# A change to a kernel

A Trainium2 kernel in Tile. Each change is traced through the code before it is run; then its result is given, and at the end why.

## The inputs

From the reference program:

~~~python
D_MODEL = 1024
BATCH = 1
SEQ = 512
DEPTH = 1
CHUNK = 64
QBLK = 128
N_MIXERS = 4
N_MEM = 256
ATT_HEADS = 16
ATT_HD = D_MODEL // ATT_HEADS
ML_HEADS = 4
ML_DK = D_MODEL // 2 // ML_HEADS
ML_DV = D_MODEL // ML_HEADS
GLA_HEADS = 4
GLA_DK = D_MODEL // 2 // GLA_HEADS
GLA_DV = D_MODEL // GLA_HEADS
GLA_RANK = 16
GLA_TAU = 16.0
XA_HEADS = 4
XA_HD = D_MODEL // XA_HEADS
D_FF = 2816
CONV_W = 3
DN_ALPHA = (2.0 * DEPTH) ** 0.25
DN_BETA = (8.0 * DEPTH) ** -0.25
LN_EPS = 1e-5
RMS_EPS = 1e-6
FOX_F_BIAS = 2.0
ML_F_BIAS = 3.0
SB_IN = 3 * D_MODEL
FOX_IN = 3 * D_MODEL + ATT_HEADS
ML_WIDTHS = [ML_HEADS * ML_DK, ML_HEADS * ML_DK, ML_HEADS * ML_DV, ML_HEADS * ML_DV, ML_HEADS, ML_HEADS]
GLA_WIDTHS = [GLA_HEADS * GLA_DK, GLA_HEADS * GLA_DK, GLA_HEADS * GLA_DV, GLA_HEADS * GLA_DV, GLA_RANK]
F32 = jnp.float32
DEPTH_2 = 2
N_A = DEPTH_2 // 2
N_B = DEPTH_2 - N_A
EPS = 1e-6
D_FF_2 = ((8 * D_MODEL + 3 * 256 - 1) // (3 * 256)) * 256
SSM_EXPAND = 2
CONV_W_2 = 4
def setup_inputs(seed=0):
    out = dict(first_inputs(seed))
    for name, value in second_inputs(seed + 1).items():
        if name != "x":
            out[name + "_2"] = value
    return out
def setup_inputs(seed=0):
    import zlib
    import numpy as np
    out = dict(_drawn_inputs(seed))
    spreads = {}
    factors = {'ffn_conv_b': 3.667, 'cmp_pos_k_2': 7.18}
    for name, (base, spread) in spreads.items():
        noise = np.random.default_rng([zlib.crc32(name.encode()), seed]).standard_normal(out[name].shape)
        drawn = base * np.exp(spread * noise) if base else spread * noise
        out[name] = __import__('jax').numpy.asarray(drawn.astype(out[name].dtype))
    for name, factor in factors.items():
        out[name] = (out[name] * factor).astype(out[name].dtype)
    return out
~~~

## The kernel

This version passes the check below. Parts that the changes do not touch are left out, as marked.

~~~python
import math
from contextlib import ExitStack
import numpy as np
import concourse.bass as bass
import concourse.tile as tile
from concourse import mybir
from concourse.masks import make_identity
from concourse._compat import with_exitstack
F32 = mybir.dt.float32
FR = mybir.dt.float32r
BF = mybir.dt.bfloat16
AF = mybir.ActivationFunctionType
ALU = mybir.AluOpType
AX = mybir.AxisListType
P = 128
T = 512
D = 1024
NT = 4
NK = 8
ALPHA = 2.0 ** 0.25
LN_EPS = 1e-5
RMS_EPS = 1e-6
NEG = -1e30
STAG = 5
NL = 4
NRAW, NWH = 4, 6
FFN_GROUPS = (6, 8, 8)
NFF = 22
MOD_ORDER = (0, 1, 2, 3, 4, 5, 12, 13, 6, 7, 8, 9, 10, 11)
COLS = {}
def _col_layout():
    at = 0
    for name, n in (("ln_g", 24), ("ln_b", 24), ("ffn_conv", 132), ("ffn_conv_b", 44),
                    ("npre_mix", 16), ("npre_ffn", 16), ("npost_mix", 16), ("npost_ffn", 16),
                    ("kv_norm", 8), ("mod_b", 96), ("kv_mod_b", 16),
                    ("ssm_conv", 96), ("ssm_conv_b", 24), ("ssm_norm", 16), ("ssm_d", 16)):
        COLS[name] = (at, n)
        at += n
    return at
NCOLS = _col_layout()
class Stream:
    def __init__(self, nc, pool, plan, raw_bufs, hl_bufs, ahead):
        self.nc, self.pool, self.plan = nc, pool, plan
        self.rb, self.hb, self.ahead = raw_bufs, hl_bufs, ahead
        self.at = 0
        self.n_dma = 0
        self.n_split = 0
        self.raw = {}
        self.hl = {}
        self.hook = None
    def _dma(self, i):
        name, ap, w = self.plan[i]
        t = self.pool.tile([P, 1024], F32, name=f"raw{i}", tag="raw", bufs=NRAW)
        self.nc.sync.dma_start(t[:, :w], ap)
        self.raw[i] = t
    def _split(self, i):
        w = self.plan[i][2]
        t = self.raw.pop(i)
        h = self.pool.tile([P, 1024], FR, name=f"wh{i}", tag="wh", bufs=self.hb)
        l = self.pool.tile([P, 1024], FR, name=f"wl{i}", tag="wl", bufs=self.hb)
        self.nc.scalar.copy(h[:, :w], t[:, :w])
        self.nc.vector.tensor_sub(l[:, :w], t[:, :w], h[:, :w].bitcast(F32))
        self.hl[i] = (h, l)
    def fill(self, upto):
        upto = min(upto, len(self.plan) - 1)
        while self.n_split <= upto:
            while self.n_dma <= self.n_split:
                self._dma(self.n_dma)
                self.n_dma += 1
            self._split(self.n_split)
            self.n_split += 1
    def group(self, names, aheads):
        at = self.at
        return [self.take(n, a, at) for n, a in zip(names, aheads)]
    def take(self, name, ahead=None, oldest=None):
        i = self.at
        assert self.plan[i][0] == name, (self.plan[i][0], name)
        self.fill(i + (self.ahead if ahead is None else ahead))
        self.at += 1
        oldest = i if oldest is None else oldest
        while self.n_dma < min(self.n_split + self.rb, len(self.plan)):
            self._dma(self.n_dma)
            self.n_dma += 1
        if self.hook and i == oldest:
            self.hook(i)
        return self.hl.pop(i)
def run_gens(*gens):
    live = [[g, float(next(g)), 0.0] for g in gens]
    stuck = set()
    while live:
# ... lines 91 to 99 left out
        if c is None:
            stuck.add(id(e))
        else:
            e[2] += c
            stuck.clear()
def rev(ap, lo, hi):
    a = ap[:, hi - 1:hi]
    return bass.AP(tensor=a.tensor, offset=a.offset, ap=[list(a.ap[0]), [-1, hi - lo]])
@with_exitstack
def kernel_body(ctx: ExitStack, tc: tile.TileContext, ins, out, dbg=None):
# ... lines 110 to 112 left out
    V, S, G = nc.vector, nc.scalar, nc.gpsimd
    cp = ctx.enter_context(tc.tile_pool(name="cp", bufs=1))
    wp = ctx.enter_context(tc.tile_pool(name="wp", bufs=1))
    bp = ctx.enter_context(tc.tile_pool(name="bp", bufs=1))
    sp = ctx.enter_context(tc.tile_pool(name="sp", bufs=4))
    pp = ctx.enter_context(tc.tile_pool(name="pp", bufs=8, space=bass.MemoryType.PSUM))
    ctx.enter_context(tc.manual_schedule())
    NG, NS = 17, 16
    uid = [0]
    def nm(s):
        uid[0] += 1
        return f"{s}_{uid[0]}"
    def gt(shape=(P, 1024), dt=F32, name="g"):
        return bp.tile(list(shape), dt, name=nm(name), tag="g", bufs=NG)
    def st(shape=(P, 512), dt=F32, name="s"):
        return bp.tile(list(shape), dt, name=nm(name), tag="s", bufs=NS)
    def bank(name="b"):
        return pp.tile([P, 512], F32, name=nm(name), tag="b", bufs=8)
    def small(w, name, bufs=3):
        return sp.tile([P, w], F32, name=nm(name), tag=name, bufs=bufs)
    def xt_pair():
        h = bp.tile([P, NK, T], FR, name=nm("xTh"), tag="xTh", bufs=1)
        l = bp.tile([P, NK, T], FR, name=nm("xTl"), tag="xTl", bufs=1)
        return h, l
    def f(ap):
        return ap.bitcast(F32)
    ident = cp.tile([P, P], F32, name="ident")
    make_identity(nc, ident)
    identb = cp.tile([P, P], BF, name="identb")
    V.tensor_copy(identb, ident)
    sbmask = cp.tile([P, P], BF, name="sbmask")
# ... lines 144 to 146 left out
    mhalf = cp.tile([P, 1], F32, name="mhalf")
    G.memset(mhalf, -0.5)
    onesr = cp.tile([P, P], FR, name="onesr")
# ... lines 150 to 153 left out
    dtb = cp.tile([32, 2], F32, name="dtb")
    nc.scalar.dma_start(dtb, ins["dtp"])
    sel = cp.tile([64, 32], F32, name="sel")
    nc.scalar.dma_start(sel, ins["sel"])
    cmaskb = cp.tile([P, P], BF, name="cmaskb")
# ... lines 159 to 161 left out
    cols = cp.tile([P, NCOLS], F32, name="cols")
    nc.scalar.dma_start(cols, ins["cols"])
    def col(name, i, n=1):
        at = COLS[name][0] + i
        return cols[:, at:at + n]
    plan = []
    def add(name, key, w=1024):
        ap = ins[key]
        return [(name, ap[i], w) for i in range(ap.shape[0])]
# ... lines 171 to 176 left out
    plan += add("xaq", "w_xaq") + add("mv", "w_mv") + add("xao", "w_xao")
    def plan_ffn(up, down, tag):
        u, d = add(tag + "u", up), add(tag + "d", down)
        j0 = 0
        for n in FFN_GROUPS:
            for j in range(j0, j0 + n):
                plan.extend([u[j], u[NFF + j]])
            for h in range(2):
                plan.extend(d[h * 11 + j0 // 2: h * 11 + (j0 + n) // 2])
            j0 += n
    plan_ffn("w_f1u", "w_f1d", "f1")
    w_ssm = {k: add("ssm" + k, "w_ssm" + k, 256 if k == "dt" else 1024) for k in ("dt", "z", "x", "B", "C")}
    plan += [w_ssm["B"][0], w_ssm["dt"][0], w_ssm["C"][0]] + w_ssm["x"][:4]
    for g in range(4):
        plan += w_ssm["z"][4 * g:4 * g + 4]
# ... lines 192 to 196 left out
    plan += add("wkv", "w_kv") + add("cmp", "w_cmp") + nsaq[:4] + add("nsag", "w_nsag", 384) + nsaq[4:]
    plan += add("nsao", "w_nsao")
    plan_ffn("w_f3u", "w_f3d", "f3")
    ws = Stream(nc, wp, plan, NRAW, NWH, 2)
    def mm3(o, lh, ll, rh, rl, start, stop):
        mm(o, lh, rl, start=start, stop=False)
        mm(o, lh, rh, start=False, stop=False)
        mm(o, ll, rh, start=False, stop=stop)
    def split(psrc, h, l, scale=None):
        if scale is None:
            S.copy(h, psrc)
            V.tensor_sub(l, psrc, f(h))
        else:
            S.mul(h, psrc, scale)
            V.scalar_tensor_tensor(l, psrc, scale, f(h), ALU.mult, ALU.subtract)
    def ws_unit(b, u, x, c0, c1):
        h, l = u
        for k in range(NK):
            sl = slice(k * P, (k + 1) * P)
            mm3(b[:, c0:c1], h[:, sl], l[:, sl], x[0][:, k, c0:c1], x[1][:, k, c0:c1],
                k == 0, k == NK - 1)
    def staggered(names, unit, evac, rest):
        us = ws.group(names, [0] * len(names))
        bs = [bank() for _ in us]
        rest = list(rest)
        for q in range(len(us) + 1):
            while rest and rest[0][0] <= q:
                rest.pop(0)[1]()
                if not rest:
                    ws.fill(ws.at + 1)
            if q < len(us):
                unit[q](us[q], bs[q], (0, 256))
        for q, (u, b) in enumerate(zip(us, bs)):
            unit[q](u, b, (256, 512))
            evac(q, b)
            yield 5.2 if q else 10.4
    def ws_stage(name, n, x, evac, stag=0, tail=None):
        yield n * 5.2
        if stag:
            yield from staggered([name] * stag, [lambda u, b, c: ws_unit(b, u, x, *c)] * stag, evac, tail)
        for q in range(stag, n):
            u = ws.take(name)
            b = bank()
            ws_unit(b, u, x, 0, 512)
            evac(q, b)
            yield 5.2
    def drive(gen):
        for _ in gen:
            pass
    def ts_mm(b, u, kk, kt, t, start, stop):
        h, l = u
        sl = slice(t * P, (t + 1) * P)
        mm3(b, kt[0][:, sl], kt[1][:, sl], h[:, kk * 512:(kk + 1) * 512],
            l[:, kk * 512:(kk + 1) * 512], start, stop)
    def run_stages(stages, t):
        for lag, what in stages:
            if 0 <= t - lag < NT:
                what(t - lag)
    def tails(stages, *places):
        return [(q, lambda t=NT + i: run_stages(stages, t)) for i, q in enumerate(places)]
    def down(name, kts, half0, half1, stages=(), last=True, final=False, nl=NL):
        n = len(kts) // 2
        yield n * 10.4
        nl = min(nl, 2 * n) if last else 0
        units = [(hf, u) for hf in range(2) for u in range(n)]
        bs = [None, None]
        def one(hf, u, w, t):
            for kk in range(2):
                ts_mm(bs[hf][t], w, kk, kts[2 * u + kk], t, u == 0 and kk == 0, u == n - 1 and kk == 1)
        for hf, u in units[:2 * n - nl]:
            if u == 0:
                bs[hf] = [bank() for _ in range(NT)]
            while kts[2 * u] is None or kts[2 * u + 1] is None:
                yield None
            w = ws.take(name)
            for t in range(NT):
                one(hf, u, w, t)
                if u == 0 and hf:
                    half0(t, bs[0][t])
                if t % 2:
                    yield 2.6
        rest = units[2 * n - nl:]
        while any(k is None for k in kts):
            yield None
        if nl:
            wl = ws.group([name] * nl, [0] * (nl - 1) + [NWH - nl])
            for hf in range(2):
                bs[hf] = bs[hf] or [bank() for _ in range(NT)]
        early = 0
        for t in range(NT):
            for (hf, u), w in zip(rest, wl if nl else ()):
                one(hf, u, w, t)
                if nl > n and (hf, u) == (0, n - 1):
                    half0(t, bs[0][t])
            if nl == n:
                while early < (NT if final else t + 1):
                    half0(early, bs[0][early])
                    early += 1
            late = stages
            if last and t == NT - 1:
                late = [s for s in stages if s[0] < 2]
                run_stages([s for s in stages if s[0] > 1], t)
                ws.fill(ws.at + 2)
            half1(t, bs[1][t])
            run_stages(late, t)
            if nl:
                yield 1.3 * nl
    def to_xT(src, t, x, ga, gb):
        sl = slice(t * P, (t + 1) * P)
        x32 = gt((P, NK, P), name="x32")
        bs = [bank() for _ in range(2)]
        for k in range(NK):
            nc.tensor.transpose(bs[k // 4][:, k % 4 * P:(k % 4 + 1) * P], src[:, k * P:(k + 1) * P], ident)
        for i in range(4):
            S.activation(x32[:, i, :], bs[0][:, i * P:(i + 1) * P], AF.Identity, bias=gb(i), scale=ga(i))
        for i in range(4):
            V.tensor_scalar(x32[:, 4 + i, :], bs[1][:, i * P:(i + 1) * P], ga(4 + i), gb(4 + i), ALU.mult, ALU.add)
        for q in range(2):
            ks = slice(4 * q, 4 * q + 4)
            S.copy(x[0][:, ks, sl], x32[:, ks, :])
            V.tensor_sub(x[1][:, ks, sl], x32[:, ks, :], f(x[0][:, ks, sl]))
    def rstd(var, eps, name="rs"):
        ve = small(1, "ve")
        V.tensor_scalar(ve, var, eps, None, ALU.add)
        r = small(1, name)
        G.tensor_tensor(r, ve, mhalf, ALU.pow)
        return r
    def rstd_sum(ss):
        ve = small(1, "ve")
        V.tensor_scalar(ve, ss, 1.0 / D, RMS_EPS, ALU.mult, ALU.add)
        r = small(1, "rs")
        G.tensor_tensor(r, ve, mhalf, ALU.pow)
        return r
    h = [None] * NT
    hsp = tc.dram_tile([T, D], F32, name="hsp")
    modc = cp.tile([P, 112], F32, name="modc")
    modp = [None]
    crow = cp.tile([P, D], F32, name="crow")
    class Mods:
        def __init__(self):
            self.order = [(8 * i + j, k) for i in MOD_ORDER for j in range(8) for k in range(2)]
            self.at, self.loaded, self.limit = 0, 0, 0
            self.raw = []
        def start(self):
            src = ins["c"]
            nc.scalar.dma_start(crow, bass.AP(tensor=src.tensor, offset=src.offset, ap=[[0, P], [1, D]]))
        def _load(self, upto):
            while self.loaded < min(upto, len(self.order)):
                r = st(name="mraw")
                nc.scalar.dma_start(r, ins["w_mod"][self.order[self.loaded]])
                self.raw.append(r)
                self.loaded += 1
        def step(self, n=1):
            for _ in range(n):
                self._step()
        def _step(self):
# ... lines 353 to 364 left out
            if self.at % 16 == 1:
                modp[0] = sp.tile([P, 8, 2], F32, name=nm("modp"), tag="modp", bufs=2)
# ... lines 367 to 369 left out
            if self.at % 16 == 0:
                i -= 7
                bias = col("mod_b", i, 8) if i < 96 else col("kv_mod_b", i - 96, 8)
                m = modc[:, i:i + 8]
                V.tensor_add(m, modp[0][:, :, 0], modp[0][:, :, 1])
                V.tensor_add(m, m, bias)
        def until(self, idx):
            self.limit = (MOD_ORDER.index(idx) + 1) * 16
        def finish(self):
            while self.at < self.limit:
                self._step()
    mods = Mods()
    def diag_prep(cl, n):
        gh = sp.tile([P, n], FR, name=nm("gh"), tag="gh", bufs=2)
        gl = small(n, "gl", bufs=2)
        V.tensor_copy(gh, cl)
        V.tensor_sub(gl, cl, f(gh))
        ds = []
        for src in (f(gh), gl):
            d = st((P, n, P), FR, name="dg")
            V.tensor_tensor(d, ident.unsqueeze(1).to_broadcast([P, n, P]),
                            src.unsqueeze(2).to_broadcast([P, n, P]), ALU.mult)
            ds.append(d)
        return ds
    def diag_rows(ds):
        b = bank()
        for q, d in enumerate(ds):
            mm(b, onesr, d.rearrange("p a b -> p (a b)"), start=q == 0, stop=q == 1)
        return b
    def gate_row(gate, npost):
        name, idx = npost
        gc = small(8, "gc", bufs=2)
        V.tensor_mul(gc, modc[:, gate * 8:gate * 8 + 8], col(name, idx * 8, 8))
        gp = gt(name="gp")
        for hf in range(2):
            ds = diag_prep(gc[:, hf * 4:hf * 4 + 4], 4)
            yield gp
            S.copy(gp[:, hf * 512:(hf + 1) * 512], diag_rows(ds))
        yield gp
    rows = {}
    def row(key, i):
        t = gt(name="row")
        src = ins[key]
        nc.scalar.dma_start(t, bass.AP(tensor=src.tensor, offset=src.offset + i * D, ap=[[0, P], [1, D]]))
        return t
    stats = {}
    def ln_half(t, b, hf):
        sl = slice(hf * 512, (hf + 1) * 512)
        V.scalar_tensor_tensor(h[t][:, sl], h[t][:, sl], ALPHA, b, ALU.mult, ALU.add)
        if hf == 0:
            stats[t] = small(12, "bst", bufs=5)
        V.bn_stats(stats[t][:, hf * 6:(hf + 1) * 6], h[t][:, sl])
    def ln_stat(t):
        mv = small(2, "mv")
        V.bn_aggr(mv, stats.pop(t))
        stats[t] = mv, rstd(mv[:, 1:2], LN_EPS)
    def ln_norm(t, cut=512):
        mv, r = stats.pop(t)
        xh = gt(name="xh")
        nmr = small(1, "nmr")
        V.scalar_tensor_tensor(nmr, mv[:, 0:1], -1.0, r, ALU.mult, ALU.mult)
        S.activation(xh[:, :cut], h[t][:, :cut], AF.Identity, bias=nmr, scale=r)
        if cut < D:
            V.tensor_scalar(xh[:, cut:], h[t][:, cut:], mv[:, 0:1], r, ALU.subtract, ALU.mult)
        return xh
    x = xt_pair()
    for q in range(4):
        r = wp.tile([P, 1024], F32, name=f"xraw{q}", tag="raw", bufs=NRAW)
# ... lines 438 to 465 left out
    SB_GRP = ((0, 1), (2,), (3,))
# ... lines 467 to 546 left out
    def mem_dma(eng):
        for q in range(2):
            r = gt((P, 4, 256), name="memraw")
            eng.dma_start(r, ins["memT"][:, 4 * q:4 * q + 4, :])
            memraw.append(r)
    def mem_split():
        memT.clear()
        for r in memraw:
            mh, ml = gt((P, 4, 256), FR, name="mh"), gt((P, 4, 256), FR, name="ml")
            S.copy(mh, r)
            V.tensor_sub(ml, r, f(mh))
            memT.append((mh, ml))
        memraw.clear()
# ... lines 560 to 594 left out
    def residual(t, src, grow, brow):
        G.tensor_tensor(h[t], src, grow, ALU.mult)
        G.tensor_tensor(h[t], h[t], brow, ALU.add)
    def ln_stage(name, kts, idx):
        rows, state = [], {"x": None}
        def half1(t, b):
            if t == 0:
                rows.extend([row("ln_g", idx), row("ln_b", idx)])
            ln_half(t, b, 1)
            ln_stat(t)
        def norm(t):
            xh[t] = ln_norm(t)
        def after(t):
            if state["x"] is None:
                state["x"] = xt_pair()
            to_xT(xh[t], t, state["x"], lambda k: col("ln_g", idx * 8 + k), lambda k: col("ln_b", idx * 8 + k))
            residual(t, xh.pop(t), *rows)
            if idx == 0:
                if "ln0" in dbg:
                    nc.sync.dma_start(dbg["ln0"][t * P:(t + 1) * P, :], h[t])
                G.dma_start(hsp[t * P:(t + 1) * P, :], h[t])
                h[t] = None
        stages = [(1, after), (0, norm)]
        return down(name, kts, lambda t, b: ln_half(t, b, 0), half1, stages), state, tails(stages, 2)
    def load_h(src):
        for t in range(NT):
            h[t] = gt(name="h")
            nc.scalar.dma_start(h[t], src[t * P:(t + 1) * P, :])
# ... lines 623 to 625 left out
        ws.hook = (lambda i: mods.step(2)) if it < 8 else None
# ... lines 627 to 647 left out
        for _, go in tail:
# ... lines 649 to 651 left out
    def xa_evac(i, b):
        o = gt((P, 2, T), FR, name="xq")
        split(b, o[:, 0, :], o[:, 1, :], scale=1.0 / 16.0)
        qT[i] = o
# ... lines 656 to 660 left out
        def trans(t, p):
            for hh in range(2):
                for m in range(2):
                    nc.tensor.transpose(tb[2 * hh + m][:, t * P:(t + 1) * P],
                                        p[:, hh, m * P:(m + 1) * P], ident)
# ... lines 666 to 695 left out
    def xa_out(hp):
        yield 5.2
        for hh in range(2):
            for dk in range(2):
                i = 4 * hp + 2 * hh + dk
                b = bank()
                for m in range(2):
                    cs = slice(i * P, (i + 1) * P)
                    mm3(b, vm[m][0][:, cs], vm[m][1][:, cs], pxT[hp, 2 * hh + m][:, 0, :],
                        pxT[hp, 2 * hh + m][:, 1, :], m == 0, m == 1)
                o = gt((P, 2, T), FR, name="xo")
                split(b, o[:, 0, :], o[:, 1, :])
                att[i] = (o[:, 0, :], o[:, 1, :])
                yield 1.3
    def seq(*gens):
        gens = list(gens)
        tot = [next(g) for g in gens]
        yield sum(tot)
        for g in gens:
            yield from g
    def q_part(n, **kw):
        base = [0]
        return ws_stage("xaq", n, x, None, **kw)
    mem_dma(G)
    drive(ws_stage("xaq", 4, x, xa_evac, stag=4, tail=tail))
    mem_split()
    run_gens(ws_stage("xaq", 4, x, lambda i, b: xa_evac(4 + i, b)), xa_scores(0))
# ... lines 723 to 730 left out
        for _, go in tail:
# ... lines 732 to 735 left out
    mods.until(5)
    ws.hook = lambda i: mods.step(2)
    def conv3(b, i):
        c = st(name="c3")
        S.activation(c, b, AF.Identity, bias=col("ffn_conv_b", i), scale=col("ffn_conv", 2 * 44 + i))
        if behind:
            behind.pop(0)()
        V.scalar_tensor_tensor(c[:, 1:], b[:, :T - 1], col("ffn_conv", 44 + i), c[:, 1:], ALU.mult, ALU.add)
        V.scalar_tensor_tensor(c[:, 2:], b[:, :T - 2], col("ffn_conv", i), c[:, 2:], ALU.mult, ALU.add)
        return c
    def ffn(tag, act, tail, amid=()):
        amid = list(amid)
        j0 = 0
        for gi, n in enumerate(FFN_GROUPS):
            held = {}
            kk = []
            def evac(i, b, j0=j0, kk=kk, held=held, gi=gi):
                j = j0 + i // 2
                o = act(j, i % 2, b, held)
                if o is not None:
                    kk.append(o)
                    if gi == 2 and amid:
                        amid.pop(0)()
            drive(ws_stage(tag + "u", 2 * n, x, evac, stag=STAG if gi == 0 else 0, tail=tail))
            yield gi, kk
            j0 += n
    behind = []
    def act1(j, which, b, held):
# ... lines 764 to 768 left out
        g = held.pop(0)
        o = gt((P, 2, T), FR, name="pT")
        def gate():
            V.tensor_mul(c, c, g)
            split(c, o[:, 0, :], o[:, 1, :])
        behind.append(gate)
        return (o[:, 0, :], o[:, 1, :])
    for gi, kk in ffn("f1", act1, tail):
        while behind:
            behind.pop(0)()
        if gi < 2:
            def part(t, b, hf, gi=gi):
                sl = slice(hf * 512, (hf + 1) * 512)
                if gi == 0:
                    V.scalar_tensor_tensor(h[t][:, sl], h[t][:, sl], ALPHA, b, ALU.mult, ALU.add)
                else:
                    V.tensor_add(h[t][:, sl], h[t][:, sl], b)
            drive(down("f1d", kk, lambda t, b: part(t, b, 0), lambda t, b: part(t, b, 1), last=False))
    last_k = kk
    grow, brow = row("ln_g", 2), row("ln_b", 2)
    def half2(t, b, hf):
        sl = slice(hf * 512, (hf + 1) * 512)
        V.tensor_add(h[t][:, sl], h[t][:, sl], b)
        if hf == 0:
            stats[t] = small(12, "bst", bufs=5)
        V.bn_stats(stats[t][:, hf * 6:(hf + 1) * 6], h[t][:, sl])
    def half2b(t, b):
        half2(t, b, 1)
        ln_stat(t)
    rr = {}
    def rms_a(t):
        xh[t] = gt(name="xh")
        ss = small(1, "ss")
        S.activation(xh[t], h[t], AF.Square, accum_out=ss)
        rr[t] = ss
    def rms_b(t):
        rr[t] = rstd_sum(rr[t])
    def rms_c(t):
        r = rr.pop(t)
        S.mul(xh[t][:, :512], h[t][:, :512], r)
        V.tensor_scalar(xh[t][:, 512:], h[t][:, 512:], r, None, ALU.mult)
    def spill(t):
        nc.scalar.dma_start(hsp[t * P:(t + 1) * P, :], h[t])
        h[t] = None
    def norm2(t):
        z = ln_norm(t)
        for eng, sl in ((G, slice(640, 1024)), (V, slice(0, 640))):
            eng.tensor_tensor(h[t][:, sl], z[:, sl], grow[:, sl], ALU.mult)
            eng.tensor_tensor(h[t][:, sl], h[t][:, sl], brow[:, sl], ALU.add)
        rms_a(t)
    def norm2c(t):
        rms_c(t)
        if "ln2" in dbg:
            nc.sync.dma_start(dbg["ln2"][t * P:(t + 1) * P, :], h[t])
        spill(t)
    state = {"x": None}
    def ada(sc, sh, gname, gidx):
        a = small(8, "adaA", bufs=3)
        V.scalar_tensor_tensor(a, modc[:, sc * 8:sc * 8 + 8], 1.0, col(gname, gidx * 8, 8), ALU.add, ALU.mult)
        return (lambda k: a[:, k:k + 1]), (lambda k: modc[:, sh * 8 + k:sh * 8 + k + 1])
    ws.hook = None
    mods.finish()
    aA, aB = ada(1, 0, "npre_mix", 0)
    def after2(t):
        if state["x"] is None:
            state["x"] = xt_pair()
        to_xT(xh.pop(t), t, state["x"], aA, aB)
    acsr = st((72, T), FR, name="acsr")
    chk = st(name="chk")
    nc.scalar.dma_start(chk[64:72], ins["chunk"])
    G.tensor_copy(acsr[64:72, :], chk[64:72])
    stages = [(1, rms_b), (2, after2), (1, norm2c), (0, norm2)]
    drive(down("f1d", last_k, lambda t, b: half2(t, b, 0), half2b, stages))
    tail = tails(stages, 1, 4)
    x = state["x"]
    if "ln2" in dbg:
        return
    dcols = st((P, 3, NT, 32), name="dcols")
    dtc, tlc, dec = (dcols[:, q] for q in range(3))
    acsd = tc.dram_tile([64, T], F32, name="acsd")
    dts = {}
    def dt_steps():
        yield 1.0
        r = slice(0, 32)
        b = dts.pop("b")
        xb, u, w, dt_, d = (st(name=n) for n in ("dx", "du", "dw", "dt", "dd"))
        S.activation(xb[r], b[r], AF.Identity, bias=dtb[:, 0:1])
        S.activation(u[r], xb[r], AF.Abs)
        S.activation(u[r], u[r], AF.Exp, scale=-1.0)
        an = small(1, "an", 1)
        S.activation(an[r], dtb[:, 1:2], AF.Exp)
        V.tensor_scalar(w[r], u[r], 1.0, None, ALU.add)
        yield 0.1
        S.activation(dt_[r], w[r], AF.Ln)
        V.scalar_tensor_tensor(d[r], w[r], 1.0, u[r], ALU.subtract, ALU.subtract)
        V.reciprocal(w[r], w[r])
        V.tensor_mul(d[r], d[r], w[r])
        V.tensor_sub(dt_[r], dt_[r], d[r])
        V.scalar_tensor_tensor(dt_[r], xb[r], 0.0, dt_[r], ALU.max, ALU.add)
        yield 0.1
        acs, tl = u, d
        V.tensor_scalar(w[r], dt_[r], an[r], -1.0, ALU.mult, ALU.mult)
        el = small(4, "el", 1)
# ... lines 872 to 892 left out
        b3 = bank()
        mm(b3[:, :P], onesf[:32, :], dg[r, :P], start=True, stop=True)
        V.tensor_copy(dec, b3[:, :P].rearrange("p (c j) -> p c j", c=NT))
        yield 0.7
    def conv4(b, i, c):
        S.activation(c, b, AF.Identity, bias=col("ssm_conv_b", i), scale=col("ssm_conv", 72 + i))
        for k in range(1, 4):
            V.scalar_tensor_tensor(c[:, k:], b[:, :T - k], col("ssm_conv", (3 - k) * 24 + i), c[:, k:],
                                   ALU.mult, ALU.add)
        silu()
        raw_c.append(c)
    raw_c = []
    def silu():
        if raw_c:
            c = raw_c.pop()
            S.activation(c, c, AF.Silu)
    xs, Bn, Cn, yst, sz = {}, {}, {}, {}, {}
    def in_evac(kind, i, b):
        if kind == "dt":
            dts["b"] = b
        elif kind == "B":
# ... lines 914 to 918 left out
        elif kind == "z":
            sz[i] = st(name="sz")
            S.activation(sz[i], b, AF.Silu)
            silu()
        else:
            if i % 2 == 0:
                xs[i // 2] = gt((P, 2, T), name="xs")
            conv4(b, i, xs[i // 2][:, i % 2, :])
    def in_unit(u, b, c0, c1, m=P):
        for k in range(NK):
            sl = slice(k * m, (k + 1) * m)
            mm3(b[:m, c0:c1], u[0][:, sl], u[1][:, sl], x[0][:, k, c0:c1], x[1][:, k, c0:c1], k == 0, k == NK - 1)
    def in_dense(seq_):
        yield 5.2 * len(seq_)
        for kind, i in seq_:
            u = ws.take("ssm" + kind)
            b = bank()
            in_unit(u, b, 0, T)
            in_evac(kind, i, b)
            yield 5.2
    class Group:
        def __init__(self, g):
            self.g, self.hs = g, slice(g * 8, g * 8 + 8)
            self.S, self.xt, self.m, self.eb = [], {}, {}, {}
        def P(self):
            g, hs = self.g, self.hs
            self.selh = selh = gt((72, 8, P), FR, name="selh")
            S.copy(selh[0:64], sel[:, hs].unsqueeze(2).to_broadcast([64, 8, P]))
            for q in range(2):
# ... lines 948 to 957 left out
            for c in range(NT):
                cs = slice(c * P, (c + 1) * P)
                mm(b[:, cs], Bn[g][:, cs], Cn[g][:, cs], start=True, stop=True)
            Bn.pop(g)
            S.copy(self.CB, b)
            self.sel2 = st((64, 8, 64), FR, name="sel2")
            S.copy(self.sel2, sel[:, hs].unsqueeze(2).to_broadcast([64, 8, 64]))
            self.xdt = []
# ... lines 966 to 981 left out
        def St(self, c):
            b = bank()
            mm(b, self.B[:, c * P:(c + 1) * P], self.xt.pop(c), start=True, stop=True)
            s = st(name="S")
            if c == 0:
                S.copy(s, b)
            else:
                V.tensor_tensor(s.rearrange("p (j e) -> p j e", j=8),
                                self.S[-1].rearrange("p (j e) -> p j e", j=8),
                                dec[:, c, self.hs].unsqueeze(2).to_broadcast([P, 8, 64]), ALU.mult)
                V.tensor_add(s, s, b)
            self.S.append(s)
        def A(self, j):
# ... lines 995 to 1001 left out
            b = bank()
            mm(b, self.sel2[:, 2 * j:2 * j + 2, :].rearrange("p a b -> p (a b)"), acsr[0:64, :], start=True, stop=True)
            eb = self.eb[j] = st(name="eb")
            S.activation(eb, b, AF.Exp)
            V.tensor_tensor(m, m, self.CB.unsqueeze(1).to_broadcast([P, 2, T]), ALU.mult)
        def Y(self, j):
# ... lines 1008 to 1011 left out
            for hh in range(2):
                for c in range(NT):
                    cs = slice(c * P, (c + 1) * P)
                    mm(yb[hh * 64:hh * 64 + 64, cs], self.xdt[c][:, j * P + hh * 64:j * P + hh * 64 + 64],
                       m[:, hh, cs], start=True, stop=True)
            for c in range(1, NT):
                cs = slice(c * P, (c + 1) * P)
                mm(ib[:, cs], self.S[c - 1][:, j * P:(j + 1) * P], Cn[g][:, cs], start=True, stop=True)
            if j % 2 == 0:
                yst[jj // 2] = gt((P, 2, T), name="y")
# ... lines 1022 to 1026 left out
            if j == 0:
                self.sq = st(name="sacc")
                S.activation(self.sq, y, AF.Square)
            else:
                S.activation(eb, y, AF.Square)
                G.tensor_tensor(self.sq, self.sq, eb, ALU.add)
            if j == 3:
                Cn.pop(g)
        def F(self):
            b = bank()
            for c in range(NT):
                mm(b[:, c:c + 1], self.sq[:, c * P:(c + 1) * P], onesf[:, 0:1], start=True, stop=True)
            gr, self.rg = small(4, "gr"), small(4, "rg")
            V.tensor_scalar(gr, b[:, 0:4], 1.0 / 512.0, RMS_EPS, ALU.mult, ALU.add)
            G.tensor_tensor(self.rg, gr, mhalf.to_broadcast([P, 4]), ALU.pow)
        def N0(self):
            self.ds = diag_prep(self.rg, 4)
        def N(self):
            rb = diag_rows(self.ds)
            for j in range(4):
                jj = 4 * self.g + j
                y = yst[jj // 2][:, j % 2, :]
                V.scalar_tensor_tensor(y, y, col("ssm_norm", jj), rb, ALU.mult, ALU.mult)
            xs.pop(2 * self.g), xs.pop(2 * self.g + 1)
    first = [("B", 0), ("dt", 0), ("C", 0), ("x", 0)]
    dtg = dt_steps()
    def first_evac(q, b):
        in_evac(*first[q], b)
        if q == 1:
            next(dtg)
            next(dtg)
    drive(staggered(["ssm" + k for k, _ in first],
                    [lambda u, b, c, m=32 if k == "dt" else P: in_unit(u, b, *c, m) for k, _ in first],
                    first_evac, tail))
    for i in range(1, 4):
        drive(in_dense([("x", i)]))
        if i < 3:
            next(dtg)
    kts = [None] * 16
    def keep(i):
        y = yst[i // 2][:, i % 2, :]
        if i < 8:
            hi, lo = xy[0][:, i, :], xy[1][:, i, :]
        else:
            o = gt((P, 2, T), FR, name="yT")
            hi, lo = o[:, 0, :], o[:, 1, :]
        S.copy(hi, y)
        V.tensor_sub(lo, y, f(hi))
        kts[i] = (hi, lo)
        if i % 2:
            yst.pop(i // 2)
    def dense_units(g):
        z = [("z", 4 * g + j) for j in range(4)]
        if g < 3:
            return z + [("B", g + 1), ("C", g + 1)] + [("x", 4 * g + 4 + j) for j in range(4)]
        return z
    Gr = [Group(g) for g in range(4)]
    def scan_steps(g):
        q = Gr[g]
        return [
            [q.P] + ([lambda: next(dtg)] if g == 0 else []),
            [lambda: q.X(0), lambda: q.X(1)],
            [lambda: q.X(2), lambda: q.St(0), lambda: q.A(0)],
# ... lines 1090 to 1097 left out
    def post_stage(name, kts, gp, ypart, ab, final=None, done=None):
        yg, s0, r1 = {}, {}, {}
        state = {"x": None}
        def half(t, b, hf):
            sl = slice(hf * 512, (hf + 1) * 512)
            if ypart is None:
                y, src = st(name="yg"), b
            else:
                y = src = ypart[t, hf]
                V.tensor_add(y, y, b)
            ss = small(1, "ss0", bufs=10)
            j = st(name="junk")
            S.activation(j, src, AF.Square, accum_out=ss)
            V.tensor_mul(y, src, gp[:, sl])
            yg[t, hf], s0[t, hf] = y, ss
        def half1(t, b):
            half(t, b, 1)
            ss = small(1, "ss")
            V.tensor_tensor(ss, s0.pop((t, 0)), s0.pop((t, 1)), ALU.add)
            r1[t] = rstd_sum(ss)
        def add(t):
            r = r1.pop(t)
            for hf in range(2):
                sl = slice(hf * 512, (hf + 1) * 512)
                V.scalar_tensor_tensor(h[t][:, sl], yg.pop((t, hf)), r, h[t][:, sl], ALU.mult, ALU.add)
            if final is None:
                rms_a(t)
            else:
                final(t)
        def scale(t):
            rms_c(t)
            if done is not None:
                done(t)
        def turn(t):
            if callable(ab):
                ab(t, xh.pop(t))
                return
            if state["x"] is None:
                state["x"] = xt_pair()
            to_xT(xh.pop(t), t, state["x"], *ab)
        stages = [(0, add)] if final else [(1, rms_b), (2, turn), (1, scale), (0, add)]
        return (down(name, kts, lambda t, b: half(t, b, 0), half1, stages, final=bool(final)), state,
                tails(stages, 1, 4))
    gpg, gps = gate_row(2, ("npost_mix", 0)), []
    for g in range(4):
        steps = scan_steps(g)
        if g:
            q = Gr[g - 1]
            steps[1] = [q.F] + steps[1]
            steps[2] = [q.N0] + steps[2]
            steps[3] = [q.N] + steps[3]
        if g == 3:
            steps[0] += [lambda: next(gpg)]
            steps[1] += [lambda: next(gpg)]
            steps[2] += [lambda: gps.append(next(gpg))]
        for u, todo in zip(dense_units(g), steps):
            drive(in_dense([u]))
            for go in todo:
                go()
    xy = xt_pair()
    gen, pst, tail = post_stage("ssmo", kts, gps[0], None, ada(4, 3, "npre_ffn", 0))
    next(gen)
    q = Gr[3]
    for i in range(4):
        keep(i)
    rest = [steps[4], steps[5], steps[6], steps[7], steps[8], [q.F, q.N0], [q.N]]
    for u in range(6):
        for i in (2 * u + 4, 2 * u + 5):
            if i < 12:
                keep(i)
        for _ in range(2):
            next(gen)
# ... lines 1170 to 1173 left out
    mods.until(11)
    ws.hook = lambda i: mods.step(2)
    for i in range(12, 16):
        keep(i)
    for t in range(NT):
        h[t] = gt(name="h")
        G.dma_start(h[t], hsp[t * P:(t + 1) * P, :])
    drive(gen)
    x = pst["x"]
    kts = None
    if "xm0" in dbg:
        for _, go in tail:
# ... lines 1186 to 1189 left out
    def act2(j, which, b, held):
        if which == 0:
            c = st(name="sa")
            S.activation(c, b, AF.Silu)
            held[0] = c
            return None
        c = held.pop(0)
        V.tensor_mul(c, c, b)
        o = gt((P, 2, T), FR, name="pT")
        split(c, o[:, 0, :], o[:, 1, :])
        return (o[:, 0, :], o[:, 1, :])
    def ffn2(tag, gate, npost, tail, ab, final=None, done=None):
        yp, rows = {}, gate_row(gate, npost)
        gps = []
        for gi, kk in ffn(tag, act2, tail, [lambda: gps.append(next(rows))] * 3):
            if gi == 2:
                break
            def part(t, b, hf, gi=gi):
                if gi == 0:
                    yp[t, hf] = st(name="yp")
                    S.copy(yp[t, hf], b)
                else:
                    V.tensor_add(yp[t, hf], yp[t, hf], b)
            drive(down(tag + "d", kk, lambda t, b: part(t, b, 0), lambda t, b: part(t, b, 1), last=False))
        gen, pst, rest = post_stage(tag + "d", kk, gps[0], yp, ab, final, done)
        drive(gen)
        return pst["x"], rest
    xr = [None] * NT
    def to_raw(src, t):
        xr[t] = gt((P, NK, P), name="xr")
        for q in range(2):
            b = bank()
            for i in range(4):
                k = 4 * q + i
                nc.tensor.transpose(b[:, i * P:(i + 1) * P], src[:, k * P:(k + 1) * P], ident)
            S.copy(xr[t][:, 4 * q:4 * q + 4, :], b.rearrange("p (k t) -> p k t", k=4))
    def affine(t, dst, tmp, ga, gb):
        sl = slice(t * P, (t + 1) * P)
        for k in range(NK):
            if k % 4 < 2:
                S.activation(tmp[:, k, :], xr[t][:, k, :], AF.Identity, bias=gb(k), scale=ga(k))
            else:
                V.tensor_scalar(tmp[:, k, :], xr[t][:, k, :], ga(k), gb(k), ALU.mult, ALU.add)
            if k % 4 == 3:
                ks = slice(k - 3, k + 1)
                S.copy(dst[0][:, ks, sl], tmp[:, ks, :])
                V.tensor_sub(dst[1][:, ks, sl], tmp[:, ks, :], f(dst[0][:, ks, sl]))
    state = {"x": None}
    def kv_after(t, src):
        if state["x"] is None:
            state["x"] = xt_pair()
            state["ab"] = ada(13, 12, "kv_norm", 0)
        to_raw(src, t)
        tmp = gt((P, NK, P), name="x32")
        affine(t, state["x"], tmp, *state["ab"])
    def spill0(t):
        if "xf0" in dbg:
            nc.sync.dma_start(dbg["xf0"][t * P:(t + 1) * P, :], h[t])
        spill(t)
    _, tail = ffn2("f2", 5, ("npost_ffn", 0), tail, kv_after, done=spill0)
    x = state["x"]
    ws.hook = None
    mods.finish()
    if "xf0" in dbg:
        return
    pe = cp.tile([P, 2, 2, 8], F32, name="pe")
# ... lines 1256 to 1260 left out
    camask = cp.tile([P, P], BF, name="camask")
# ... lines 1262 to 1264 left out
    cpmask = cp.tile([P, NT, 32], BF, name="cpmask")
# ... lines 1266 to 1287 left out
    wl, at0 = [], ws.at
# ... lines 1289 to 1301 left out
    wl = None
# ... lines 1303 to 1320 left out
    XX = {}
# ... lines 1322 to 1348 left out
    def rotary(v, n, t):
        c = rope[:, t, 0].unsqueeze(1).to_broadcast([P, n, 16])
        sn = rope[:, t, 1]
        ta = st((P, n, 16), name="ta")
        G.tensor_tensor(ta[:, :, 0:8], v[:, :, 8:16], sn[:, 0:8].unsqueeze(1).to_broadcast([P, n, 8]), ALU.mult)
        G.tensor_tensor(ta[:, :, 8:16], v[:, :, 0:8], sn[:, 8:16].unsqueeze(1).to_broadcast([P, n, 8]), ALU.mult)
        G.tensor_tensor(v[:, :, 0:16], v[:, :, 0:16], c, ALU.mult)
        G.tensor_tensor(v[:, :, 0:16], v[:, :, 0:16], ta, ALU.add)
# ... lines 1357 to 1359 left out
    KB = st((P, 2, 64), name="KB")
    G.memset(KB, 0.0)
    VB = st((P, 2, P), FR, name="VB")
# ... lines 1363 to 1382 left out
    def compress2(ty):
        b = bank()
        for q in range(2):
            nc.tensor.transpose(b[:, q * P:(q + 1) * P], hsd[ty][:, q], ident)
        hT[ty] = st((P, 2, P), name="hT")
        S.copy(hT[ty].rearrange("p a b -> p (a b)"), b[:, :256])
# ... lines 1389 to 1427 left out
    def gates_mm():
        w = ws.take("nsag")
        b = bank()
        in_unit(w, b, 0, T, 48)
        sg = st(name="sg")
        S.activation(sg[0:48], b[0:48], AF.Sigmoid)
        gb[0] = sg
    def gates_tr():
        sg = gb.pop(0)
        b = bank()
        for t in range(NT):
            nc.tensor.transpose(b[:, t * 48:(t + 1) * 48], sg[0:48, t * P:(t + 1) * P], ident[:48, :48])
        V.tensor_copy(gts, b[:, :192].rearrange("p (t j) -> p t j", t=NT))
# ... lines 1441 to 1444 left out
        def turn(t):
            b = bank()
            for pr in range(4):
                nc.tensor.transpose(b[:, pr * P:(pr + 1) * P],
                                    qt[t][:, hf * 512 + pr * P:hf * 512 + (pr + 1) * P], ident)
            qc[t] = st(name="qc")
            S.copy(qc[t], b)
            rotary(qt[t][:, hs].rearrange("p (e d) -> p e d", e=8), 8, t)
# ... lines 1453 to 1464 left out
    def cmp_scores(hf, t):
        tp, i = t // 2, t % 2
        if i == 0:
            cs_[hf, tp] = bank("cs")
            mm(cs_[hf, tp].rearrange("p (t e c) -> p t e c", t=2, e=8), identb,
               cpmask[:, 2 * tp:2 * tp + 2].unsqueeze(2).to_broadcast([P, 2, 8, 32]), start=True, stop=False)
        b, q = cs_[hf, tp], qc.pop(t)
        for pr in range(4):
            at = i * 256 + pr * 64
            mm(b[:, at:at + 64], q[:, pr * P:(pr + 1) * P], KB[:, hf], start=False, stop=i == 1 and pr == 3)
    def cmp_soft_a(hf, tp):
        b = cs_.pop((hf, tp)).rearrange("p (e c) -> p e c", e=16)
        p = pc[hf, tp] = st((P, 16, 32), name="pc")
        mx = small(16, "cmx", 2)
        V.tensor_reduce(mx, b, AX.X, ALU.max)
        V.tensor_scalar(mx, mx, -1e20, None, ALU.max)
        V.tensor_tensor(p, b, mx.unsqueeze(2).to_broadcast([P, 16, 32]), ALU.subtract)
    def cmp_exp(hf, tp):
        S.activation(pc[hf, tp], pc[hf, tp], AF.Exp)
    def cmp_soft_b(hf, tp):
        p = pc[hf, tp]
        sm = small(16, "csm", 2)
        V.tensor_reduce(sm, p, AX.X, ALU.add)
        V.tensor_scalar(sm, sm, 1e-30, None, ALU.max)
        V.reciprocal(sm, sm)
        g3 = gts[:, 2 * tp:2 * tp + 2, 24 * hf:24 * hf + 24].rearrange("p t (e b) -> p t e b", b=3)[:, :, :, 0]
        V.tensor_tensor(sm.rearrange("p (t e) -> p t e", t=2), sm.rearrange("p (t e) -> p t e", t=2), g3, ALU.mult)
        G.tensor_tensor(p, p, sm.unsqueeze(2).to_broadcast([P, 16, 32]), ALU.mult)
# ... lines 1493 to 1505 left out
    def spare(q, name):
        return wp.tile([P, 2, T], FR, name=nm(name), tag=("wh", "wl", "raw")[q], bufs=(NWH, NWH, NRAW)[q])
    Qs, sc, pt, nx, px, ob = {}, {}, {}, {}, {}, {}
    kts = [None] * 8
# ... lines 1510 to 1524 left out
    A_GRP = ((3,), (0, 2), (1,))
    def at_s(it, q):
        pr, hh, br = it
        K = Kx[br, 2 * (pr // 4) + hh]
        qs = Qs[pr][:, hh]
        b = sbank[q]
        at = 0
# ... lines 1532 to 1539 left out
    def at_m(it, q):
        if q == 0:
            nx[it] = small(4, "amx", 4)
        at = 0
        for i in A_GRP[q]:
            w = (i + 1) * P
            V.tensor_reduce(nx[it][:, i:i + 1], sbank[q][:, at:at + w], AX.X, ALU.max, negate=True)
            at += w
    def at_x(it, q):
        if q == 0:
            px[it] = {}, small(4, "asm", 4), gt(name="p")
        tiles, sm, big = px[it]
        p = big[:, q * 512:(q + 1) * 512] if q < 2 else st((P, 256), name="p")
        at = 0
        for i in A_GRP[q]:
            w = (i + 1) * P
            S.activation(p[:, at:at + w], sbank[q][:, at:at + w], AF.Exp, bias=nx[it][:, i:i + 1],
                         accum_out=sm[:, i:i + 1])
            tiles[i] = p[:, at:at + w]
            at += w
    def at_g(it):
        pr, hh, br = it
        sm = px[it][1]
        V.reciprocal(sm, sm)
        V.tensor_tensor(sm, sm, gts[:, :, 3 * (2 * pr + hh) + 1 + br], ALU.mult)
    def at_r(it):
        tiles, sm, _ = px[it]
        for i in (3, 1) if it[0] > 1 else (1,):
            G.tensor_scalar(tiles[i], tiles[i], sm[:, i:i + 1], None, ALU.mult)
    def at_r2(it):
        tiles, sm, _ = px[it]
        V.tensor_scalar(tiles[2], tiles[2], sm[:, 2:3], None, ALU.mult)
    def at_r0(it):
        tiles, sm, _ = px[it]
        for i in (0,) if it[0] > 1 else (0, 3):
            S.mul(tiles[i], tiles[i], sm[:, i:i + 1])
    T_GRP = ((0,), (1,), (2, 3))
    def at_t(it, q):
        tiles, b, at = px[it][0], tbank[q], 0
        for s_ in T_GRP[q]:
            for i in range(s_, NT):
                nc.tensor.transpose(b[:, at + (i - s_) * P:at + (i - s_ + 1) * P],
                                    tiles[i][:, s_ * P:(s_ + 1) * P], ident)
            at += (NT - s_) * P
        if q == 0:
            pt[it] = []
        if q == 2:
            px.pop(it)
        pt[it].append((b, at))
    def at_l(it):
        banks, pt[it] = pt[it], {}
        for q, (grp, (b, at)) in enumerate(zip(T_GRP, banks)):
            o = spare(q, "pT")
            split(b[:, :at], o[:, 0, :at], o[:, 1, :at])
            at = 0
            for s_ in grp:
                w = (NT - s_) * P
                pt[it][s_] = o[:, 0, at:at + w], o[:, 1, at:at + w]
                at += w
# ... lines 1599 to 1613 left out
    def at_c(it):
        pr, hh, br = it
        if br:
            o = ob.pop((pr, hh))
            if hh == 0:
                ob[pr] = st(name="o32")
            tmp = st(name="oc")
            S.copy(tmp[0:64], o[64:128])
            V.tensor_add(ob[pr][hh * 64:hh * 64 + 64], o[0:64], tmp[0:64])
    def at_o(it):
        pr, hh, br = it
        if hh and br:
            o, k = ob.pop(pr), gt((P, 2, T), FR, name="oT")
            if pr < 7:
                G.tensor_copy(k[:, 0, :], o)
                G.tensor_sub(k[:, 1, :], o, f(k[:, 0, :]))
            else:
                split(o, k[:, 0, :], k[:, 1, :])
            kts[pr] = (k[:, 0, :], k[:, 1, :])
    def probs(it):
        for q in range(len(A_GRP)):
            at_s(it, q)
            at_m(it, q)
        for q in range(len(A_GRP)):
            at_x(it, q)
        at_g(it)
        at_r(it)
    def first_scores():
        sbank.extend(bank("sc") for _ in A_GRP)
        probs(items[0])
        at_r0(items[0])
        at_r2(items[0])
    def whole(gen, *a):
        return lambda: drive(gen(*a))
# ... lines 1648 to 1654 left out
    ws.rb = 1
# ... lines 1656 to 1670 left out
    gen, gp8, nsao = None, gate_row(8, ("npost_mix", 1)), []
    def nsao_start():
        nsao.extend(post_stage("nsao", kts, gp, None, ada(10, 9, "npre_ffn", 1)))
        next(nsao[0])
    tbank = [bank("tp") for _ in T_GRP]
    for n in range(-1, len(items)):
        def at(k, what, *a):
            if 0 <= n + k < len(items):
                what(items[n + k], *a)
# ... lines 1680 to 1720 left out
    ws.rb = NRAW
# ... lines 1722 to 1727 left out
    kts = None
    if "xm1" in dbg:
        for _, go in tail:
# ... lines 1731 to 1734 left out
    def store(t):
        nc.sync.dma_start(out[t * P:(t + 1) * P, :], h[t])
    ffn2("f3", 11, ("npost_ffn", 1), tail, None, final=store)
def _ws(w):
    k, m = w.shape
    return w.reshape(k // P, P, m // P, P).transpose(2, 1, 0, 3).reshape(m // P, P, k // P * P)
def _ts(w):
    k, n = w.shape
    return w.reshape(k // 256, 2, P, n // 512, 512).transpose(3, 0, 2, 1, 4).reshape(-1, P, 1024)
def _cols(a):
    return np.ascontiguousarray(a, dtype=np.float32).reshape(-1, P).T
def layout(i):
# ... lines 1747 to 1780 left out
    half = 8
# ... lines 1782 to 1790 left out
    a["chunk"] = np.tile(-np.repeat(np.eye(NT, dtype=np.float32), P, axis=1), (2, 1))
    a["sel"] = np.tile(np.eye(32, dtype=np.float32), (2, 1))
# ... lines 1793 to 1804 left out
def kernel(**inputs):
# ... lines 1806 to 1811 left out
    for name, a in arrays.items():
        feed[f"in_{name}_dram"] = a
        ins[name] = nc.dram_tensor(f"in_{name}_dram", a.shape, mybir.dt.from_np(a.dtype), kind="ExternalInput").ap()
    out = nc.dram_tensor("out_0_dram", (T, D), F32, kind="ExternalOutput").ap()
# ... lines 1816 to 1820 left out
~~~

## The check

Each version is built for the chip and then run in the instruction-level simulator with its race detector on. The run must end, and the outputs must be finite and agree with the reference within bounds. A version can fail by a data race, a semaphore race, a deadlock, NaN or inf, wrong values, a read of memory that it has not written, or a refusal by the build. The simulator fills memory that was never written with NaN and refuses most reads of bytes that still belong to an earlier tile. Tile gives a tile its slot at its first write; tiles of one tag take their slots in the order in which the code first writes them, while other ready work may be reordered; a deadlock over slots is found when the kernel is built.

## Change 1, to the kernel above

~~~diff
--- before.py
+++ after.py
@@ -24,7 +24,7 @@
 STAG = 5
 NL = 4
 NRAW, NWH = 4, 6
-FFN_GROUPS = (6, 8, 8)
+FFN_GROUPS = (8, 8, 6)
 NFF = 22
 MOD_ORDER = (0, 1, 2, 3, 4, 5, 12, 13, 6, 7, 8, 9, 10, 11)
 COLS = {}
@@ -48,6 +48,7 @@
         self.raw = {}
         self.hl = {}
         self.hook = None
+        self.apart = {}
     def _dma(self, i):
         name, ap, w = self.plan[i]
         t = self.pool.tile([P, 1024], F32, name=f"raw{i}", tag="raw", bufs=NRAW)
@@ -56,8 +57,11 @@
     def _split(self, i):
         w = self.plan[i][2]
         t = self.raw.pop(i)
-        h = self.pool.tile([P, 1024], FR, name=f"wh{i}", tag="wh", bufs=self.hb)
-        l = self.pool.tile([P, 1024], FR, name=f"wl{i}", tag="wl", bufs=self.hb)
+        if i in self.apart:
+            h, l = self.apart[i](), self.apart[i]()
+        else:
+            h = self.pool.tile([P, 1024], FR, name=f"wh{i}", tag="wh", bufs=self.hb)
+            l = self.pool.tile([P, 1024], FR, name=f"wl{i}", tag="wl", bufs=self.hb)
         self.nc.scalar.copy(h[:, :w], t[:, :w])
         self.nc.vector.tensor_sub(l[:, :w], t[:, :w], h[:, :w].bitcast(F32))
         self.hl[i] = (h, l)
@@ -254,7 +258,7 @@
                 what(t - lag)
     def tails(stages, *places):
         return [(q, lambda t=NT + i: run_stages(stages, t)) for i, q in enumerate(places)]
-    def down(name, kts, half0, half1, stages=(), last=True, final=False, nl=NL):
+    def down(name, kts, half0, half1, stages=(), last=True, final=False, nl=NL, apart=0):
         n = len(kts) // 2
         yield n * 10.4
         nl = min(nl, 2 * n) if last else 0
@@ -279,7 +283,9 @@
         while any(k is None for k in kts):
             yield None
         if nl:
-            wl = ws.group([name] * nl, [0] * (nl - 1) + [NWH - nl])
+            for i in range(apart):
+                ws.apart[ws.at + i] = lambda: gt(dt=FR, name="wx")
+            wl = ws.group([name] * nl, [0] * (nl - 1) + [NWH - nl + apart])
             for hf in range(2):
                 bs[hf] = bs[hf] or [bank() for _ in range(NT)]
         early = 0
@@ -838,7 +844,7 @@
     nc.scalar.dma_start(chk[64:72], ins["chunk"])
     G.tensor_copy(acsr[64:72, :], chk[64:72])
     stages = [(1, rms_b), (2, after2), (1, norm2c), (0, norm2)]
-    drive(down("f1d", last_k, lambda t, b: half2(t, b, 0), half2b, stages))
+    drive(down("f1d", last_k, lambda t, b: half2(t, b, 0), half2b, stages, nl=6, apart=2))
     tail = tails(stages, 1, 4)
     x = state["x"]
     if "ln2" in dbg:
~~~

### Trace

1. The hunks in order.
- `FFN_GROUPS` goes from (6, 8, 8) to (8, 8, 6). It touches `plan_ffn`, `ffn`, the length of `kk` in all three FFNs, the number of live `pT` tiles in tag "g" (17 slots), and PSUM tag "b".
- `Stream.__init__` gains the dict `self.apart`.
- `_split` takes h and l from `self.apart[i]()` for marked plan indices, instead of tags "wh" and "wl" (6 slots each).
- `down` gains `apart=0`.
- `down` marks the first `apart` units of the last group as `gt(dt=FR, name="wx")` (tag "g", [P, 1024]) and raises the last lookahead to `NWH - nl + apart`.
- The last `f1d` call passes `nl=6, apart=2`.

2. Plan against takes. Groups now start at j0 = 0, 8, 16. The down slices per half are [0:4], [4:8], [8:11], giving 8, 8 and 6 units. `down` has n = len(kts)//2 = 4, 4, 3 and takes 2n units, half 0 first. Both `plan_ffn` and `ffn` read the same constant, so the name assert in `take` holds and unit u pairs with kts[2u], kts[2u+1].

3. The last `f1d`: n = 3, nl = min(6, 6) = 6, so `units[:0]` is empty and `rest` holds all six units. For each t, (0,0), (0,1), (0,2) run, then `nl > n and (hf, u) == (0, n - 1)` calls `half0(t)` once, then half 1 follows. `nl == n` is false, so there is no second `half0`. `start` is set at u == 0, kk == 0 and `stop` at u == 2, kk == 1, one group per bank.

4. Do the apart marks take effect? Let A be `ws.at` on entry. The last "u" take was index A-1 with the default ahead of 2, so `fill(A+1)` has already split A and A+1 into wh/wl. The marks are set for `ws.at + 0` and `ws.at + 1`, the same two indices. `_split` never sees them again, so no `wx` tile is made. All six units sit in wh/wl.

5. Slots of wh/wl. The aheads are [0,0,0,0,0, 6-6+2 = 2]. The sixth take calls `fill(A+7)`, so A+6 and A+7 are split before the t loop. With six slots, wh[A+6] needs the slot of wh[A], released only after A's last reader, `one(0, 0, w, 3)` at t = 3. The `scalar.copy` into wh[A+6] and the `tensor_sub` into wl[A+6] are traced ahead of every t loop instruction on ScalarE and VectorE. `tc.manual_schedule()` suggests that trace order is kept, and the Trainium skill ("PSUM — Partial Sum Buffer") states that both queues are strict FIFO. Taking the worst case, both engines stall until A is released.

6. Can PE reach t = 3 with both engines stalled? Eight banks are drawn up front, `bs[0][0..3]` and `bs[1][0..3]`, out of 8. The previous holders are "u" banks, freed by their evacuations (`conv3` and the rest of `act1`), which are traced earlier. The `gate` splits that write `pT` are flushed by `while behind` before this `down`. Splits A+2 to A+5 precede the blocked split in both queues, and need the slots of A-4 to A-1, which the earlier matmuls free. So every matmul operand is ready without the blocked instructions.

7. Is anything on PE ahead of t = 3's matmuls that depends on ScalarE or VectorE? `stages = [(1, rms_b), (2, after2), (1, norm2c), (0, norm2)]`.
- t = 0: `half0(0)`, `half2b(0)`, `norm2(0)`. No PE instruction.
- t = 1: `rms_b(0)`, `norm2c(0)`, `norm2(1)`. No PE instruction.
- t = 2: after the matmuls, `run_stages(late, 2)` runs `after2(0)`, which is `to_xT(xh.pop(0), ...)` with eight `nc.tensor.transpose`.
- t = 3: `one(0, 0, A, 3)` is traced after those transposes.

8. The transposes of `after2(0)` read xh[0], written by `rms_c(0)` through `S.mul` and `V.tensor_scalar`. They also need two banks. Both of these writes are traced after the split of A+6. The chain in trace order: ACT copy into wh[A+6] waits for the release of wh[A]; that waits for t = 3's matmul; that stands behind the transposes on PE, where matmuls run in program order per the Trainium skill ("TensorE: Matmul & The Clock Gate"); the transposes wait for `S.mul` on ACT, behind the blocked copy. This is a cycle.

9. Is the count consistent with the passing constants? Before, nl = 4 gave lookahead 6-4 = 2: four held plus two ahead equals six, exactly NWH. Now six held plus two ahead equals eight against six. The `apart` tiles were to supply the missing two, and step 4 shows they are never made. The overcommit is two slots in each of wh and wl.

10. Could reordering dissolve the cycle? If the scheduler defers the blocked copy and runs other ready ACT and DVE work, the loop finishes. Tag order only binds wh and wl, and the next writes there are later indices. So without fixed order the build would pass. The lines defining what `manual_schedule` fixes are not shown. The printed code points to fixed order: the lag tables, `behind`, the cost yields and the exact lookahead `NWH - nl` make most sense where trace order is issue order.

11. The other FFNs. In `ffn2` the last group has n = 3, nl = 4: units (0,0), (0,1) run first on four banks, `rest` is (0,2), (1,0), (1,1), (1,2). `half0(t)` fires at (0,2), since 4 > 3. The lookahead is 2, six slots in all. `amid` needs three pops at gi == 2, and six outputs arrive, so `gps[0]` exists.

12. Tag "g" in group 0 now holds 8 `pT` instead of 6, with four `h`, plus tail tiles `xh`, `x32` and rows. That is near 16 or 17 of 17 early only if all overlap, but the tail runs during the first five staggered units, before most `pT` exist. Group 1 holds 8 + 4. No shortage is shown here; part of `act1` is left out.

13. Weighing. Indices, banks and values close in steps 2, 3 and 11. The one fault is the overcommit of wh/wl at the last `f1d`, because the apart marks arrive after A and A+1 were split. With trace order kept per engine it forms the cycle of step 8 on every schedule, found at build time before any run. The forecast is a deadlock over slots, with a pass left open only if the blocked split may be deferred.

Verdict before the run: it deadlocks (chance of passing: 17 in 100).

### Result

The version deadlocked.

~~~text
DeadlockException: Deadlock detected!
Tile wh130_6607 (needed by I-6609, InstTensorCopy from kernel.py::65) is waiting for a slot of tag 'wh' of pool 'wp' (bufs=6); all of that tag's slots are held by wh124_6497, wh125_6535, wh126_6585, wh127_6591, wh128_6597, wh129_6603.
Tile raw134_6617 (needed by I-6618, InstDMACopy from kernel.py::55) is waiting for a slot of tag 'raw' of pool 'wp' (bufs=4); all of that tag's slots are held by raw130_6589, raw131_6595, raw132_6601, raw133_6615.
If the tiles on a line above must be live at the same time, raise bufs= for their tag or give some of them another tag.
  line 1822, in kernel: with _tile.TileContext(nc) as tc:
~~~

## Trying a fix

Steps 4, 5 and 9 found this fault: A is 124, so wh124 to wh129 fill all six slots and wh130 waits. The raw134 line is its consequence. The marks must name units not yet split: the group's last two, 128 and 129.

~~~diff
--- before.py
+++ after.py
@@ -285,5 +285,5 @@
         if nl:
             for i in range(apart):
-                ws.apart[ws.at + i] = lambda: gt(dt=FR, name="wx")
+                ws.apart[ws.at + nl - 1 - i] = lambda: gt(dt=FR, name="wx")
             wl = ws.group([name] * nl, [0] * (nl - 1) + [NWH - nl + apart])
             for hf in range(2):
~~~

Units 124 to 127 plus 130 and 131 now fill the six wh and wl slots. Four wx tiles enter tag g beside four h, six pT and two rows: 16 of 17. The z tile makes 17; xh then reuses z's slot, and x32 reuses the first xh's after its transposes. The count closes without a spare slot, so a long-lived g tile in a left-out line would bring another deadlock; a pass is likelier. Chance of passing: 74 in 100.

The patched version passed the check.

The pass confirms that marking units not yet split removes the wait, and that (8, 8, 6), `nl=6` and `apart=2` build and give right values, though not on a chip. The patch cures the fault and gives up no part of the change. The forecast's 17 slots of tag "g" rest partly on left-out lines; the pass shows that the tag suffices, not that peak. Only this call passes `apart`, so no other place needs mending.

## Why change 1 failed

The deciding rule is that of the last group in `down`: units held plus units split ahead of the t loop, less those given another tag, must fit `NWH`. `_split` reads `self.apart` once, so a mark counts only if set before that index is split. The kernel before the change had no marks and kept the rule with `nl` = 4, since 4 + (6 - 4) = 6.

On a chip. The build stops while the instructions are being ordered, so no program exists and nothing reaches a chip.

The trace in hindsight. Step 4 decided it, and steps 5 and 9 turned it into eight tiles against six slots.

The result settles the doubt of step 10: no deferral of the blocked split saved the build. Steps 5, 8 and 10 rested on a guess about `tc.manual_schedule()`. The message names the slot wait but not the cycle of step 8, which stays likely.

Steps 6 and 12 leaned on left-out lines of `act1`. The patched version keeps (8, 8, 6) and passes through all three FFNs, which bears out steps 2, 11 and 12. The wait on "raw" was not foreseen.

To carry over. When a change moves some tiles of a prefetching stream to another tag and raises the lookahead to match, check which indices the earlier lookahead has already allocated when the mark is set. Then recount held plus ahead against `bufs`, and count the moved tiles in their new tag. A sum above `bufs` deadlocks only where the release of the awaited slot needs work ordered behind the waiting write. With `STAG` = 5, `staggered` holds five units and splits two more against six slots, yet the kernel passes, because the second half of the first unit needs nothing from behind that split.
